# A change to a kernel

A Trainium2 kernel in Tile. Each change is traced through the code before it is run; then its result is given, and at the end why.

## The inputs

From the reference program:

~~~python
D_MODEL = 1024
BATCH = 1
SEQ = 512
DEPTH = 2
RET_HEAD_DIM = 128
RET_WIDTH = D_MODEL // 2
RET_HEADS = RET_WIDTH // RET_HEAD_DIM
HGRN_HEAD_DIM = 128
HGRN_WIDTH = D_MODEL - RET_WIDTH
HGRN_HEADS = HGRN_WIDTH // HGRN_HEAD_DIM
MIX_WIDTH = RET_WIDTH + HGRN_WIDTH
IN_WIDTHS = [RET_WIDTH] * 4 + [HGRN_WIDTH] * 5
IN_COLS = sum(IN_WIDTHS)
RET_CHUNK = 128
HGRN_CHUNK = 64
ROPE_BASE = 10000.0
N_EXPERTS = 16
CAPACITY_FACTOR = 2
EXPERT_FF = 1024
NORM_EPS = 1e-6
kernel_name = "hymba_style_retention_hgrn2_expert_choice_encoder"
_drawn_inputs = setup_inputs
def setup_inputs(seed: int = 0) -> dict:
    key = jax.random.key(seed)
    ks = jax.random.split(key, 14)
    f32 = jnp.float32
    x = jax.random.normal(ks[0], (BATCH, SEQ, D_MODEL), f32)
    norm1_g = 1.0 + 0.02 * jax.random.normal(ks[1], (DEPTH, D_MODEL), f32)
    w_in = jax.random.normal(ks[2], (DEPTH, D_MODEL, IN_COLS), f32) * D_MODEL ** -0.5
    ret_norm_g = 1.0 + 0.02 * jax.random.normal(ks[3], (DEPTH, RET_WIDTH), f32)
    hgrn_norm_g = 1.0 + 0.02 * jax.random.normal(ks[4], (DEPTH, HGRN_WIDTH), f32)
    w_out = jax.random.normal(ks[5], (DEPTH, MIX_WIDTH, D_MODEL), f32) * MIX_WIDTH ** -0.5
    lower_bounds = 0.1 * jax.random.normal(ks[6], (DEPTH, HGRN_WIDTH), f32)
    norm2_g = 1.0 + 0.02 * jax.random.normal(ks[7], (DEPTH, D_MODEL), f32)
    w_router = jax.random.normal(ks[8], (DEPTH, D_MODEL, N_EXPERTS), f32) * D_MODEL ** -0.5
    w_gate = jax.random.normal(ks[9], (DEPTH, N_EXPERTS, D_MODEL, EXPERT_FF), f32) * D_MODEL ** -0.5
    w_up = jax.random.normal(ks[10], (DEPTH, N_EXPERTS, D_MODEL, EXPERT_FF), f32) * D_MODEL ** -0.5
    w_down = jax.random.normal(ks[11], (DEPTH, N_EXPERTS, EXPERT_FF, D_MODEL), f32) * EXPERT_FF ** -0.5
    final_norm_g = 1.0 + 0.02 * jax.random.normal(ks[12], (D_MODEL,), f32)
    return {"x": x, "norm1_g": norm1_g, "w_in": w_in, "ret_norm_g": ret_norm_g,
            "hgrn_norm_g": hgrn_norm_g, "w_out": w_out, "lower_bounds": lower_bounds,
            "norm2_g": norm2_g, "w_router": w_router, "w_gate": w_gate, "w_up": w_up,
            "w_down": w_down, "final_norm_g": final_norm_g}
def setup_inputs(seed=0):
    import zlib
    import numpy as np
    out = dict(_drawn_inputs(seed))
    spreads = {}
    factors = {'ret_norm_g': 8.966,
     'hgrn_norm_g': 8.664,
     'lower_bounds': 7.022,
     'final_norm_g': 8.324,
     'norm2_g': 4.857}
    for name, (base, spread) in spreads.items():
        noise = np.random.default_rng([zlib.crc32(name.encode()), seed]).standard_normal(out[name].shape)
        drawn = base * np.exp(spread * noise) if base else spread * noise
        out[name] = __import__('jax').numpy.asarray(drawn.astype(out[name].dtype))
    for name, factor in factors.items():
        out[name] = (out[name] * factor).astype(out[name].dtype)
    return out
~~~

## The kernel

This version passes the check below. Parts that the changes do not touch are left out, as marked.

~~~python
from collections import deque
from contextlib import ExitStack
import numpy as np
import concourse.bass as bass
import concourse.tile as tile
from concourse import mybir
F32 = mybir.dt.float32
F32R = mybir.dt.float32r
BF = mybir.dt.bfloat16
U8 = mybir.dt.uint8
AF = mybir.ActivationFunctionType
OP = mybir.AluOpType
P = 128
S = 512
D = 1024
NT = S // P
ND = D // P
NH = 4
DEPTH = 2
NE = 16
CAP = 64
EPS = 1e-6
LEVELS = (1, 2, 4, 8, 16, 32, 64)
N_SLOTS = 21
PIECES = ((0, 512), (512, 256), (768, 256))
# ... lines 26 to 39 left out
    scale = P ** -0.5
# ... lines 41 to 55 left out
class Kernel:
    def __init__(self, ctx, tc, a, out, depth=DEPTH, dump=None):
        self.tc, self.nc, self.a, self.out = tc, tc.nc, a, out
        self.depth, self.dump = depth, dump or {}
        pool = lambda name, bufs, **k: ctx.enter_context(tc.tile_pool(name=name, bufs=bufs, **k))
# ... lines 61 to 73 left out
    def slot(self, shape, dt=F32):
        if not self.free:
            raise MemoryError(f"no slot: {[t.name for _, t in self.owner.values()]} {list(self.loaded)}")
        i = self.free.popleft()
        self.n += 1
        t = self.sp.tile([P] + list(shape), dt, tag=f"s{i}", name=f"s{i}_{self.n}")
        self.owner[id(t)] = (i, t)
        return t
    def put(self, *tiles):
        for t in tiles:
            i, _ = self.owner.pop(id(t))
            self.free.append(i)
    def tmp2(self, dt=F32, shape=(512,)):
        self.n += 1
        return self.t2.tile([P] + list(shape), dt, tag="t2", name=f"t2_{self.n}")
    def tmp4(self, shape=(1024,), dt=F32):
        self.n += 1
        return self.t4.tile([P] + list(shape), dt, tag="t4", name=f"t4_{self.n}")
    def small(self, shape, dt=F32, tag=None, bufs=None):
        self.n += 1
        tag = tag or "sm" + "x".join(map(str, shape))
        return self.sm.tile([P] + list(shape), dt, tag=tag, name=f"sm_{self.n}", bufs=bufs)
    def pj(self):
        self.n += 1
        return self.ps.tile([P, 512], F32, tag="pj", name=f"pj_{self.n}", bufs=4)
    def pb(self):
        self.n += 1
        return self.ps.tile([P, 512], F32, tag="pb", name=f"pb_{self.n}", bufs=4)
    def plan(self):
        a = self.a
        for l in range(self.depth):
            for g in self.GROUPS:
                for j in range(2):
                    self.wq.append((("in", l, g, j), a["w_in"][l, j * 512:(j + 1) * 512, g * 512:(g + 1) * 512]
# ... lines 108 to 112 left out
            for q in range(NE // 2):
# ... lines 114 to 118 left out
                if q < NE // 2 - 1:
                    for j in range(4):
                        for e in (2 * q, 2 * q + 1):
                            self.wq.append((("w_down", l, e, j), a["w_down"][l, e, j * 256:(j + 1) * 256, :]
                                            .rearrange("(k p) c -> p k c", p=P), [2, 1024]))
                else:
                    for i, (lo, n) in enumerate(PIECES):
                        m = 1024 // n
                        for j in range(ND // m):
                            self.wq.append((("w_down", l, i, j),
                                            [a["w_down"][l, e, j * m * P:(j + 1) * m * P, lo:lo + n]
                                             .rearrange("(k p) c -> p k c", p=P) for e in (2 * q, 2 * q + 1)],
                                            [2, m, n]))
    def pump(self, reserve=0, until=None, ahead=99, kinds=None):
        while self.wq and (kinds is None or self.wq[0][0][0] in kinds or until is not None) and ((len(self.free) > reserve and len(self.loaded) < ahead
                              and self.early() < self.EARLY) or until is not None):
            key, src, shape = self.wq.popleft()
            t = self.slot(shape)
            for i, part in enumerate(src if isinstance(src, list) else [src]):
                self.nc.sync.dma_start(t[:, i] if isinstance(src, list) else t, part)
            self.loaded[key] = t
            if key == until:
                return
    def early(self):
        return sum(1 for k in self.loaded if k[1] > self.layer)
    def take(self, key):
        if key not in self.loaded:
            self.pump(until=key)
        return self.loaded.pop(key)
    def consts(self):
        nc, a, cp = self.nc, self.a, self.cp
        self.rows = self.tmp2(shape=(P,))[:16]
        nc.sync.dma_start(self.rows, a["norm1_g"].rearrange("l (h p) -> (l h) p", p=P))
        self.ident = cp.tile([P, P], F32, name="ident")
        nc.sync.dma_start(self.ident, a["ident"])
        self.eps = cp.tile([P, 1], F32, name="eps")
        nc.vector.memset(self.eps, EPS)
        self.root()
        self.pick = cp.tile([P, 2, 32], F32, name="pick")
# ... lines 158 to 160 left out
    def norm_gain(self):
        nc = self.nc
        pt = self.pb()
        nc.tensor.transpose(pt[:, :16], self.rows, self.ident[:16, :16])
        self.cols1 = self.cp.tile([P, 16], F32, name="cols1")
        nc.vector.tensor_copy(self.cols1, pt[:, :16])
    def more_consts(self):
        nc, a, cp = self.nc, self.a, self.cp
        q = nc.gpsimd
        rows = self.tmp2(shape=(P,))[:40]
        r = 0
        for nm in ("ret_norm_g", "hgrn_norm_g", "lower_bounds", "norm2_g"):
            n = 16 if nm == "norm2_g" else 8
            q.dma_start(rows[r:r + n], a[nm].rearrange("l (h p) -> (l h) p", p=P))
            r += n
        pt = self.pb()
        nc.tensor.transpose(pt[:, :40], rows, self.ident[:40, :40])
        self.cols = cp.tile([P, 40], F32, name="cols")
        nc.vector.tensor_copy(self.cols, pt[:, :40])
        self.lmask = cp.tile([P, len(LEVELS), P], U8, name="lmask")
        lm = self.tmp4([len(LEVELS), P])
        q.dma_start(lm, a["lmask"])
        nc.gpsimd.tensor_copy(self.lmask, lm)
        for nm, shape in (("slots", [CAP]), ("slotcol", [1]), ("fold", [NE]), ("dec_k", [NH, 2])):
            t = cp.tile([P] + shape, F32, name=nm)
            setattr(self, nm, t)
            q.dma_start(t, a[nm])
        u = self.tmp2(shape=(P,))
        q.dma_start(u, a["upto"])
        self.upto, self.all = cp.tile([P, P], BF, name="upto"), cp.tile([P, P], BF, name="all")
        nc.gpsimd.tensor_copy(self.upto, u)
        nc.gpsimd.memset(self.all, 1.0)
        self.lower_bound()
    def lower_bound(self):
        nc, cp = self.nc, self.cp
        lb = cp.tile([P, 8, 4], F32, name="lbwork")
        l0, l1 = self.cols[:, 16:20], self.cols[:, 20:24]
        v = nc.vector
        v.tensor_tensor(lb[:, 0], l0, l1, op=OP.max)
        v.tensor_tensor(lb[:, 1], l0, lb[:, 0], op=OP.subtract)
        v.tensor_tensor(lb[:, 2], l1, lb[:, 0], op=OP.subtract)
        nc.scalar.activation(lb[:, 1:3], lb[:, 1:3], AF.Exp)
        v.tensor_tensor(lb[:, 3], lb[:, 1], lb[:, 2], op=OP.add)
# ... lines 204 to 206 left out
        v.tensor_tensor(lb[:, 5], lb[:, 1], lb[:, 2], op=OP.add)
        v.tensor_tensor(lb[:, 6], lb[:, 5], lb[:, 1], op=OP.subtract)
        v.tensor_scalar(lb[:, 7], lb[:, 6], -1.0, 1.0, op0=OP.mult, op1=OP.add)
        self.lb, self.omlb = lb[:, 6], lb[:, 7]
    def view(self, t, off, dims):
        return bass.AP(tensor=t.tensor, offset=t.offset + off, ap=[list(t.ap[0])] + [list(d) for d in dims])
    def squares(self, tt, part, lo, n, engine):
        nc = self.nc
        hv, s = self.h[tt // 2][:, tt % 2, lo:lo + n], self.ss[:, part, tt:tt + 1]
        junk = self.tmp2(BF)[:, :n]
        if engine is nc.scalar:
            nc.scalar.activation(junk, hv, AF.Square, accum_out=s)
        else:
            nc.vector.scalar_tensor_tensor(junk, hv, 1.0, hv, op0=OP.mult, op1=OP.mult, accum_out=s)
    def new_squares(self):
        self.ss = self.small([3, NT], tag="ss", bufs=2)
    def root(self):
        self.nc.scalar.activation(self.small([1], tag="root", bufs=1), self.eps, AF.Sqrt)
    def rstd(self, a, b, out=None):
        nc, v = self.nc, self.nc.vector
        w = self.small([4, NT], tag="rstd")[:, :, a:b]
        out = w[:, 3] if out is None else out
        v.scalar_tensor_tensor(w[:, 0], self.ss[:, 0, a:b], D * EPS, self.ss[:, 1, a:b], op0=OP.add, op1=OP.add)
        nc.scalar.activation(w[:, 1], w[:, 0], AF.Sqrt, scale=1.0 / D)
        v.reciprocal(w[:, 1], w[:, 1])
        v.tensor_tensor(w[:, 2], w[:, 1], w[:, 1], op=OP.mult)
        v.scalar_tensor_tensor(w[:, 2], w[:, 2], -0.5 / D, w[:, 0], op0=OP.mult, op1=OP.mult)
        v.scalar_tensor_tensor(out, w[:, 2], 1.5, w[:, 1], op0=OP.add, op1=OP.mult)
        return out
    def load_h(self, src):
        self.h = [self.slot([2, D]) for _ in range(2)]
        for tt in range(NT):
            self.nc.sync.dma_start(self.h[tt // 2][:, tt % 2], src[:, tt])
    def begin(self, l):
        self.mix_layer, self.nsplit, self.parts, self.wo = l, 0, {}, {}
        self.mH, self.mL = [None] * 2, [None] * 2
        self.xg = [self.slot([4, S]) for _ in range(2)]
    def turn_in(self, ks, banks):
        for tt in range(NT):
            for k, pt in zip(ks, banks):
                self.nc.tensor.transpose(pt[:, tt * P:(tt + 1) * P], self.h[tt // 2][:, tt % 2, k * P:(k + 1) * P],
                                         self.ident)
    def gain_in(self, ks, banks, engines):
        nc = self.nc
        for k, pt, e in zip(ks, banks, engines):
            x, g = self.xg[k // 4][:, k % 4], self.cols1[:, 8 * self.mix_layer + k:8 * self.mix_layer + k + 1]
            if e is nc.scalar:
                e.activation(x, pt, AF.Copy, scale=g)
            else:
                e.tensor_scalar(x, pt, g, None, op0=OP.mult)
    def norm1(self, l):
        nc, v = self.nc, self.nc.vector
        if l == 0:
            self.begin(0)
            self.new_squares()
            for tt in range(NT):
                self.squares(tt, 0, 0, 512, nc.scalar)
                self.squares(tt, 1, 512, 512, v)
            self.norm_gain()
            banks = [self.pb() for _ in range(4)] + [self.pj() for _ in range(4)]
            self.turn_in(range(ND), banks)
        r = self.rstd(0, NT)
        if l == 0:
            self.gain_in((0, 1, 2, 4, 3, 5, 6, 7), [banks[k] for k in (0, 1, 2, 4, 3, 5, 6, 7)],
                         (nc.scalar, v, nc.scalar, v, nc.scalar, v, nc.scalar, v))
        else:
            for tt in range(NT):
                nc.sync.dma_start(self.hd[:, tt], self.h[tt // 2][:, tt % 2])
        self.put(*self.h)
        pr = self.pb()
        for tt in range(NT):
            nc.tensor.matmul(pr[:, tt * P:(tt + 1) * P], lhsT=r[:, tt:tt + 1].to_broadcast([P, P]), rhs=self.ident,
                             start=True, stop=True)
        self.xH = [self.slot([4, S], F32R) for _ in range(2)]
        self.xL = [self.slot([4, S], F32R) for _ in range(2)]
        for k in range(ND):
            H, L = self.xH[k // 4][:, k % 4], self.xL[k // 4][:, k % 4]
            x = self.xg[k // 4][:, k % 4]
            v.tensor_tensor(x, x, pr, op=OP.mult)
            nc.scalar.activation(H, x, AF.Copy)
            (nc.gpsimd if k % 2 else v).tensor_tensor(L, x, H, op=OP.subtract)
            if k in (1, 3):
                self.split(k // 2)
        self.put(*self.xg)
    WAIT, RATE = 4, 0.7
    EARLY = 5
    BUDGET = (1.0, 1.0, 1.0, 1.0, 2.2, 1.2)
    GROUPS = (4, 5, 6, 7, 0, 1, 2, 3, 8)
    def split(self, upto):
        nc = self.nc
        while self.nsplit <= min(upto, 4 * len(self.GROUPS) - 1):
            i = self.nsplit
            self.nsplit += 1
            g, j, jj = self.GROUPS[i // 4], i % 4 // 2, i % 2
            if jj == 0:
                self.raw = self.take(("in", self.mix_layer, g, j))
            part = self.slot([2, 2, 512], F32R)
            wh, low = part[:, 0], part[:, 1]
            src = self.raw[:, 2 * jj:2 * jj + 2]
            nc.scalar.activation(wh, src, AF.Copy)
            e = nc.gpsimd if self.GROUPS[i // 4] in (7, 2) and i % 2 else nc.vector
            e.tensor_tensor(low, src, wh, op=OP.subtract)
            self.parts[i] = part
            if jj:
                self.put(self.raw)
    def proj(self, n, natural, evacuate):
        nc = self.nc
        pg = [self.pj() for _ in range(4)]
        for q in range(4):
            self.split(4 * n + q + 1)
            part = self.parts.pop(4 * n + q)
            wh, low = part[:, 0], part[:, 1]
            for c in range(4):
                cs = slice(c * P, (c + 1) * P)
                for k2 in range(2):
                    k = 2 * q + k2
                    H, L = wh[:, k2], low[:, k2]
                    xh, xl = self.xH[k // 4][:, k % 4], self.xL[k // 4][:, k % 4]
                    if natural:
                        ops = ((xh[:, cs], H), (xh[:, cs], L), (xl[:, cs], H))
                    else:
                        ops = ((H[:, cs], xh), (H[:, cs], xl), (L[:, cs], xh))
                    for i, (lhsT, rhs) in enumerate(ops):
                        nc.tensor.matmul(pg[c], lhsT=lhsT, rhs=rhs, start=(k == 0 and i == 0),
                                         stop=(k == ND - 1 and i == 2))
                if q == 3:
                    evacuate(c, pg[c])
                if c == 3:
                    self.put(part)
                yield
    def forget(self, l, d, c, ps):
        nc = self.nc
        F, K = self.F[c // 2][:, c % 2, d], self.K[c // 2][:, c % 2, d]
        nc.scalar.activation(F, ps, AF.Sigmoid)
        nc.scalar.activation(K, ps, AF.Sigmoid, scale=-1.0)
        if l > 0:
            lb, om = self.lb[:, c:c + 1], self.omlb[:, c:c + 1]
            nc.vector.tensor_scalar(F, F, om, lb, op0=OP.mult, op1=OP.add)
            nc.vector.tensor_scalar(K, K, om, None, op0=OP.mult)
    def silu_q(self, c, ps):
        nc = self.nc
        if c == 0:
            self.q = self.slot([NH, S])
        sg = self.tmp2()
        nc.scalar.activation(sg, ps, AF.Sigmoid)
        nc.vector.scalar_tensor_tensor(self.q[:, c], ps, P ** -0.5, sg, op0=OP.mult, op1=OP.mult)
    def copy_out(self, name, c, ps):
        if c == 0:
            setattr(self, name, self.slot([NT, 512]))
        self.nc.scalar.activation(getattr(self, name)[:, c], ps, AF.Copy)
    def gate_out(self, name, row, c, ps):
        nc = self.nc
        if c == 0:
            setattr(self, name, self.slot([NH, S]))
        sg = self.tmp2()
        nc.scalar.activation(sg, ps, AF.Sigmoid)
        nc.vector.scalar_tensor_tensor(getattr(self, name)[:, c], ps, self.cols[:, row + c:row + c + 1], sg,
                                       op0=OP.mult, op1=OP.mult)
    def rotate(self, name, c, ps):
        nc = self.nc
        if c == 0:
            setattr(self, name, self.slot([NH, S]))
        dst = getattr(self, name)[:, c]
        sw = self.tmp2()
        nc.scalar.activation(sw[0:64], ps[64:128], AF.Copy)
        nc.scalar.activation(sw[64:128], ps[0:64], AF.Copy)
        nc.vector.tensor_tensor(dst, ps, self.rope[:, 0], op=OP.mult)
        nc.gpsimd.tensor_tensor(sw, sw, self.rope[:, 1], op=OP.mult)
        nc.vector.tensor_tensor(dst, dst, sw, op=OP.add)
    def level_keys(self, kt, k0, m):
        kv = kt.rearrange("p (j two i) -> p j two i", two=2, i=m)
        for e in range(2):
            src = k0[:, 1 - e].rearrange("p (j two i) -> p j two i", two=2, i=m)[:, :, e]
            self.nc.scalar.activation(kv[:, :, e], src, AF.Copy)
        return kt
    def hgrn_pair(self, hp):
        nc, v = self.nc, self.nc.vector
        heads = (2 * hp, 2 * hp + 1)
        F, K = self.F[hp], self.K[hp]
        Q = self.slot([2, 2, S])
        AT, T, Tn, kd, kt, B = {}, {}, {}, {}, {}, {}
        for c in heads:
            hh = c % 2
            B[c] = self.slot([4, S])
            kd[c], AT[c], Tn[c] = B[c][:, 0], B[c][:, 2].rearrange("p (b t) -> p b t", b=NT), B[c][:, 3]
            v.tensor_tensor(kd[c], K[:, hh, 0], K[:, hh, 1], op=OP.add)
            v.tensor_tensor(Q[:, hh], F[:, hh], self.q[:, None, c].to_broadcast([P, 2, S]), op=OP.mult)
            kt[c] = self.level_keys(B[c][:, 1], K[:, hh], 1)
            T[c] = (F[:, hh], S)
            yield 1.75
        for c in heads:
            sc = self.pb().rearrange("p (b t) -> p b t", b=NT)
            for b in range(NT):
                bs = slice(b * P, (b + 1) * P)
                nc.tensor.matmul(sc[:, b], lhsT=kd[c][:, bs], rhs=self.q[:, c, bs], start=True, stop=True)
            v.tensor_tensor(AT[c], sc, self.ident[:, None, :].to_broadcast([P, NT, P]), op=OP.mult)
            yield 0.65
        for n, m in enumerate(LEVELS):
            J = S // (2 * m)
            for c in heads:
                hh = c % 2
                q0, k0 = Q[:, hh], K[:, hh]
                sc = self.pb().rearrange("p (b t) -> p b t", b=NT)
                for b in range(NT):
                    qv = self.view(q0, b * P, [[2 * m, P // (2 * m)], [S + m, 2], [1, m]])
# ... lines 412 to 423 left out
                n2 = S // (2 * m)
                dst, ds = (Tn[c], n2) if n % 2 == 0 else (F[:, hh], S)
                te = bass.AP(tensor=t.tensor, offset=to, ap=[list(t.ap[0]), [ts, 2], [2, J]])
                td = bass.AP(tensor=t.tensor, offset=to + 1, ap=[list(t.ap[0]), [ts, 2], [2, J]])
                dv = bass.AP(tensor=dst.tensor, offset=dst.offset, ap=[list(dst.ap[0]), [ds, 2], [1, J]])
                nc.gpsimd.tensor_tensor(dv, te, td, op=OP.mult)
                T[c] = (dst, ds)
                yield 1.9
        W = {}
        for c in heads:
            part = lambda x: x[:, :3 * P].rearrange("p (b t) -> p b t", b=3)
            W[c] = [part(B[c][:, 0]), part(B[c][:, 1]), part(F[:, c % 2, 0]), part(F[:, c % 2, 1])]
        for c in heads:
            hh = c % 2
            for d in range(2):
                pk = self.pb().rearrange("p (b t) -> p b t", b=NT)
                for i in range(3):
                    b = i + 1 - d
                    nc.tensor.transpose(pk[:, i], K[:, hh, d, b * P:(b + 1) * P], self.ident)
                nc.scalar.activation(W[c][d], pk[:, :3], AF.Copy)
            yield 0.4
        for c in heads:
            t, ts = T[c]
            self.states(W[c], self.v2, c, lambda d, b: t[:, d * ts + b:d * ts + b + 1])
            yield 1.0
        for c in heads:
            hh = c % 2
            if self.oh is None:
                self.oh = self.slot([NH, S])
            po = self.tile_outputs(W[c], self.v2, c, AT[c], Q[:, hh, 0, :3 * P], Q[:, hh, 1, P:])
            yield 0.5
            nc.scalar.activation(self.oh[:, c], po, AF.Copy)
            self.put(B[c])
        self.put(F, K, Q)
    def states(self, W, val, c, decay):
        nc, v = self.nc, self.nc.vector
        for d in (1, 0):
            pu = self.pb().rearrange("p (b t) -> p b t", b=NT)
            for i in range(3):
                b = i + 1 - d
                nc.tensor.matmul(pu[:, i], lhsT=W[d][:, i], rhs=val[:, b, c * P:(c + 1) * P], start=True, stop=True)
            st = W[2 + d]
            order = (0, 1, 2) if d else (2, 1, 0)
            nc.scalar.activation(st[:, order[0]], pu[:, order[0]], AF.Copy)
            for i0, i in zip(order, order[1:]):
                b = i + 1 - d
                v.scalar_tensor_tensor(st[:, i], st[:, i0], decay(d, b), pu[:, i], op0=OP.mult, op1=OP.add)
    def tile_outputs(self, W, val, c, AT, qb, qf):
        nc = self.nc
        po = self.pb()
        for b in range(NT):
            ops = [(val[:, b, c * P:(c + 1) * P], AT[:, b])]
            if b > 0:
                ops.append((W[3][:, b - 1], qf[:, (b - 1) * P:b * P]))
            if b < NT - 1:
                ops.append((W[2][:, b], qb[:, b * P:(b + 1) * P]))
            for i, (lhsT, rhs) in enumerate(ops):
                nc.tensor.matmul(po[:, b * P:(b + 1) * P], lhsT=lhsT, rhs=rhs, start=(i == 0), stop=(i == len(ops) - 1))
        return po
    def hgrn(self):
        for hp in range(2):
            yield from self.hgrn_pair(hp)
        self.put(self.q, self.v2)
    def head_rstd(self):
        nc = self.nc
        pn = self.pb()
        for c in range(NH):
            nc.tensor.matmul(pn[32 * c:32 * c + 32], lhsT=self.pick[:, 0], rhs=self.rsq[c], start=True, stop=c > 0)
        nc.tensor.matmul(pn[:32], lhsT=self.pick[:, 1], rhs=self.hsq, start=False, stop=True)
        self.rr = self.tmp2()
        nc.scalar.activation(self.rr, pn, AF.Sqrt, scale=1.0 / P, bias=self.eps)
        yield 1.0
        nc.vector.reciprocal(self.rr, self.rr)
        yield 3.3
    def row(self, r):
        pt = self.pb()
        g = 32 * (r // 32)
        self.nc.tensor.matmul(pt, lhsT=self.view(self.ident[g:g + 32], r, [[0, P]]), rhs=self.rr[g:g + 32], start=True,
                              stop=True)
        return pt
    def retention(self):
# ... lines 505 to 510 left out
        W, X, AT = {}, {}, {}
        def keys(c):
            sc, pk = self.pb().rearrange("p (b t) -> p b t", b=NT), self.pb().rearrange("p (b t) -> p b t", b=NT)
            X[c] = self.slot([4, 3, P])
            W[c], AT[c] = [X[c][:, i] for i in range(4)], self.tmp2(shape=(NT, P))
            for b in range(NT):
                bs = slice(b * P, (b + 1) * P)
                nc.tensor.transpose(pk[:, b], self.rk[:, c, bs], self.ident)
                nc.tensor.matmul(sc[:, b], lhsT=self.rk[:, c, bs], rhs=self.rq[:, c, bs], start=True, stop=True)
            for d in range(2):
                nc.scalar.activation(W[c][d], pk[:, 1 - d:4 - d], AF.Copy, scale=self.dec_k[:, c, 1 - d:2 - d])
            nc.vector.tensor_tensor(AT[c], sc, dec_in[:, c, None].to_broadcast([P, NT, P]), op=OP.mult)
        def states(c):
            g = float((1.0 - 2.0 ** (-5.0 - c)) ** P)
            self.states(W[c], self.rv, c, lambda d, b: g)
            q = self.rq[:, c].rearrange("p (b t) -> p b t", b=NT)
            for d in range(2):
                nc.gpsimd.tensor_tensor(W[c][d], q[:, d:d + 3], dec_q[:, c, 1 - d, None].to_broadcast([P, 3, P]),
                                        op=OP.mult)
        def out(c):
            zb, zf = (W[c][d].rearrange("p b t -> p (b t)") for d in range(2))
            po = self.tile_outputs(W[c], self.rv, c, AT[c], zb, zf)
            nc.scalar.activation(self.ro[:, c], po, AF.Copy)
            self.rsq[c] = AT[c].rearrange("p b t -> p (b t)")
            nc.scalar.activation(self.rsq[c], po, AF.Square)
            self.put(X[c])
# ... lines 537 to 568 left out
    def mix_out(self, row, c, ps):
# ... lines 570 to 577 left out
        for i in (c - 1, c) if c == NH - 1 else (c - 1,):
            if i >= 0:
                H, L = self.mH[1][:, i], self.mL[1][:, i]
# ... lines 581 to 595 left out
    def lead(self, gen, side=None, budget=0.0):
        credit = 0.0
        for _ in gen:
            self.pump(0, ahead=2, kinds=("in", "out"))
            credit += budget
            while side is not None and credit > 0.0:
                cost = next(side, None)
                if cost is None:
                    break
                credit -= cost
    def mixer(self, l):
        nc = self.nc
        self.norm1(l)
        self.rope = self.tmp4([2, S])
        nc.sync.dma_start(self.rope, self.a["rope"])
        self.lead(self.proj(0, False, self.silu_q))
        if l == 0:
            self.more_consts()
        self.F = [self.slot([2, 2, S]) for _ in range(2)]
        self.K = [self.slot([2, 2, S]) for _ in range(2)]
        for n, d in ((1, 1), (2, 0)):
            self.lead(self.proj(n, False, lambda c, ps: self.forget(l, d, c, ps)))
        self.oh = None
        self.hsq = self.t2.tile([P, S], F32, name=f"hsq{l}", tag="tn", bufs=1)
        hg = self.hgrn()
        B = self.BUDGET
        self.lead(self.proj(3, True, lambda c, ps: self.copy_out("v2", c, ps)), hg, B[0])
        for n, nm in ((4, "rq"), (5, "rk")):
            self.lead(self.proj(n, False, lambda c, ps: self.rotate(nm, c, ps)), hg, B[n - 3])
        self.lead(self.proj(6, True, lambda c, ps: self.copy_out("rv", c, ps)), hg, B[3])
        for _ in hg:
            pass
        wo = self.wout_split(l)
        def eighth():
            yield from self.retention()
            for _ in range(4):
                yield next(wo)
        side = eighth()
        self.lead(self.proj(7, False, lambda c, ps: self.gate_out("rg", 4 * l, c, ps)), side, B[4])
        for _ in side:
            pass
        def ninth():
            yield from self.norms()
            yield from wo
        side = ninth()
        self.lead(self.proj(8, False, lambda c, ps: self.mix_out(8 + 4 * l, c, ps)), side, B[5])
        for _ in side:
            pass
        self.put(*self.xH, *self.xL, self.oh)
        self.load_h(self.hd if l > 0 else self.xv)
        self.pump(0)
        self.output(l)
    def output(self, l):
# ... lines 649 to 653 left out
        rows = self.t2.tile([P, S], F32, tag="tn", name=f"rows{l}", bufs=1)
# ... lines 655 to 657 left out
        def step(credit):
            while work and next(work[0], True):
                work.popleft()
            while self.later and credit > 0.0:
                cost = next(self.later[0], None)
                if cost is None:
                    self.later.popleft()
                else:
                    credit -= cost
            return min(credit, 0.0)
        credit = 0.0
        for tt, f in ((0, 0), (1, 0), (0, 1), (1, 1), (2, 0), (2, 1), (3, 0), (3, 1)):
            ts, fs = slice(tt * P, (tt + 1) * P), slice(f * 512, (f + 1) * 512)
            po = self.pj()
            for k in range(ND):
                xh, xl = mH[k // 4][:, k % 4, ts], mL[k // 4][:, k % 4, ts]
                H, L = (w[:, k % 4] for w in self.wo[f, k // 4])
# ... lines 675 to 691 left out
    def turn(self, tt, f):
        nc = self.nc
        if f == 0:
            self.hT[tt] = self.tmp4([ND, P])
        pt = self.pb()
        for k in range(4):
            nc.tensor.transpose(pt[:, k * P:(k + 1) * P],
                                self.h[tt // 2][:, tt % 2, (4 * f + k) * P:(4 * f + k + 1) * P], self.ident)
        nc.scalar.activation(self.hT[tt][:, 4 * f:4 * f + 4], pt.rearrange("p (k t) -> p k t", k=4), AF.Copy)
        yield
    def router_weights(self, l):
        nc = self.nc
        self.g2 = self.cols[:, 24 + 8 * l:32 + 8 * l]
        raw = self.tmp2(shape=(ND, NE))
        nc.gpsimd.dma_start(raw, self.a["w_router"][l].rearrange("(k p) e -> p k e", p=P))
        self.wr = self.small([ND, 32], tag="wr", bufs=1)
        nc.gpsimd.memset(self.wr, 0.0)
        nc.gpsimd.tensor_tensor(self.wr[:, :, :NE], raw, self.g2[:, :, None].to_broadcast([P, ND, NE]), op=OP.mult)
    def affinity(self, tt):
# ... lines 711 to 713 left out
        pt = self.pb()[:, :P]
# ... lines 715 to 727 left out
        nc.scalar.activation(a, pl, AF.Exp, scale=r, bias=mx[:, 0:1], accum_out=mx[:, 1:2])
# ... lines 729 to 732 left out
        for _ in range(self.WAIT if tt < NT - 1 else 1):
            yield
        pt = self.pb()[:NE, :P]
# ... lines 736 to 739 left out
        if tt == 3:
            self.later.append(self.largest(best[:, 0, :CAP], pt))
            yield
        nc.scalar.activation(self.aff[:, tt * P:(tt + 1) * P], pt, AF.Copy)
        if tt == 1:
            self.later.append(self.largest(best[:, 0, :CAP], self.aff[:, :2 * P]))
        elif tt == 2:
            self.later.append(self.largest(best[:, 1, :CAP], best[:, 0]))
    def largest(self, dst, src):
        v = self.nc.vector
        w = self.tmp2()[:NE, :src.shape[1]]
        for i in range(CAP // 8):
            m8 = dst[:, 8 * i:8 * i + 8]
            v.max(m8, src)
            if i < CAP // 8 - 1:
                v.match_replace(w, m8, src, -1.0)
            src = w
            yield 0.25 + src.shape[1] / 400
    def select(self, l):
        nc, v = self.nc, self.nc.vector
        best = self.best
        a, b = best[:, 1, :CAP], best[:, 0, :CAP]
        last = self.small([1], tag="last", bufs=1)[:NE]
        v.tensor_tensor(a, a, self.view(b, CAP - 1, [[-1, CAP]]), op=OP.max)
        v.tensor_reduce(last, a, axis=mybir.AxisListType.X, op=OP.min)
        pt = self.pb()[:, :NE]
        nc.tensor.transpose(pt, last.to_broadcast([NE, P]), self.ident[:NE, :NE])
        G = self.small([2, NT, NE], BF, tag="G", bufs=1)
        edge = pt[:, None, :].to_broadcast([P, NT, NE])
        v.tensor_tensor(G[:, 0], self.affN, edge, op=OP.is_gt)
        v.tensor_tensor(G[:, 1], self.affN, edge, op=OP.is_equal)
        c = self.small([3, 2, NE], BF, tag="c", bufs=1)
        v.tensor_tensor(c[:, 0], G[:, :, 0], G[:, :, 1], op=OP.add)
        v.tensor_tensor(c[:, 1], c[:, 0], G[:, :, 2], op=OP.add)
        v.tensor_tensor(c[:, 2, 0], c[:, 1, 0], G[:, 0, 3], op=OP.add)
        pc = self.pb()[:, :2 * NT * NE].rearrange("p (a t e) -> p a t e", a=2, t=NT)
        mm = lambda o, w, x, start=False, stop=False: nc.tensor.matmul(o, lhsT=w, rhs=x, start=start, stop=stop)
        mm(pc, self.upto, G, start=True)
        mm(pc[:, :, 1], self.all, G[:, :, 0])
        mm(pc[:, :, 2], self.all, c[:, 0])
        mm(pc[:, :, 3], self.all, c[:, 1])
        mm(pc[:, 1], self.all, c[:, 2, 0, None].to_broadcast([P, NT, NE]), stop=True)
        pos = self.small([2, NT, NE], tag="posN", bufs=1)
        v.tensor_tensor(pos, G, pc, op=OP.mult)
        self.posN = pos[:, 0]
        v.scalar_tensor_tensor(self.posN, pos[:, 0], -1.0, pos[:, 1], op0=OP.add, op1=OP.add)
    def positions(self, l):
        nc = self.nc
        pt = self.pb()
        for tt in range(NT):
            nc.tensor.transpose(pt[:NE, tt * P:(tt + 1) * P], self.posN[:, tt], self.ident)
        nc.scalar.activation(self.pos, pt[:NE], AF.Copy)
    def gather(self, q):
        nc, v = self.nc, self.nc.vector
        oh = self.tmp2(shape=(NT, 2, CAP))
        for tt in range(NT):
            for e in range(2):
                v.tensor_scalar(oh[:, tt, e], self.slots, self.posN[:, tt, 2 * q + e:2 * q + e + 1],
                                self.r2[:, tt:tt + 1], op0=OP.is_equal, op1=OP.mult)
        yield
        xe = self.tmp4([ND, P])
        self.xe[q] = xe
        for k in range(0, ND, 2):
            pt = self.pb()
            for i in range(2):
                for tt in range(NT):
# ... lines 806 to 808 left out
            v.tensor_tensor(xe[:, k:k + 2], pt[:, :2 * P].rearrange("p (k c) -> p k c", k=2),
                            self.g2[:, k:k + 2, None].to_broadcast([P, 2, P]), op=OP.mult)
            yield
    def pair_rows(self, out, q, rows, at):
        for e in range(2):
            col = self.view(self.ident[at:at + NE], at + 2 * q + e, [[0, CAP]])
            self.nc.tensor.matmul(out[e * CAP:(e + 1) * CAP], lhsT=col, rhs=rows, start=True, stop=True)
    def where(self, q):
        nc, v = self.nc, self.nc.vector
        pp = self.pb()
        self.pair_rows(pp, q, self.pos, 32)
        ohT = self.tmp2(F32R)
        v.tensor_scalar(ohT, pp, self.slotcol, None, op0=OP.is_equal)
        pa = self.pb()
        self.pair_rows(pa, q, self.aff, 0)
        gate = self.small([1], tag="gate")
        junk = self.tmp2()
        v.scalar_tensor_tensor(junk, pa, 1.0, ohT, op0=OP.mult, op1=OP.mult, accum_out=gate)
        return ohT, gate
    def expert_pair(self, l, q, gather, before):
        nc, v = self.nc, self.nc.vector
        final = q == NE // 2 - 1
        xe = self.xe[q]
        pg = [self.pj() for _ in range(4)]
        for j in range(4):
            for n, nm in enumerate(("w_gate", "w_up")):
                W = [self.take((nm, l, 2 * q + e, j)) for e in range(2)]
                for k2 in range(2):
                    k = 2 * j + k2
                    for f in range(2):
                        for e in range(2):
                            nc.tensor.matmul(pg[n + 2 * f][e * CAP:(e + 1) * CAP], lhsT=xe[:, k, e * CAP:(e + 1) * CAP],
                                             rhs=W[e][:, k2, f * 512:(f + 1) * 512], start=(k == 0),
                                             stop=(k == ND - 1))
                self.put(*W)
                if q == 1 and j == n == 0:
                    self.acc = [self.slot([2, D]) for _ in range(2)]
                self.pump(0)
            if j == 0:
# ... lines 848 to 855 left out
            if q == 0:
                next(self.first, None)
        hid, hT = self.tmp4(), self.tmp4([ND, P])
        for f in range(2):
            hv = hid[:, f * 512:(f + 1) * 512]
            sg = self.tmp2()
            nc.scalar.activation(sg, pg[2 * f], AF.Sigmoid)
            v.tensor_tensor(sg, sg, pg[2 * f], op=OP.mult)
            v.tensor_tensor(hv, sg, pg[2 * f + 1], op=OP.mult)
        for _ in gather:
            pass
        for f in range(2):
            pt = self.pb()
            for k in range(4):
                nc.tensor.transpose(pt[:, k * P:(k + 1) * P], hid[:, (4 * f + k) * P:(4 * f + k + 1) * P], self.ident)
            nc.scalar.activation(hT[:, 4 * f:4 * f + 4], pt.rearrange("p (k c) -> p k c", k=4), AF.Copy)
        yH, yL = [], []
        def weigh(lo, n, py):
            if lo == 0:
                yH.append(self.tmp4(dt=F32R))
                yL.append(self.tmp4(dt=F32R))
            cs = slice(lo, lo + n)
            nc.scalar.activation(yH[0][:, cs], py, AF.Copy, scale=gate)
            v.scalar_tensor_tensor(yL[0][:, cs], py, gate, yH[0][:, cs], op0=OP.mult, op1=OP.subtract)
        def spread(tt, lo, n):
            cs = slice(lo, lo + n)
            pc = self.pb()[:, :n]
            for y in yH[0], yL[0]:
                nc.tensor.matmul(pc, lhsT=ohT[:, tt * P:(tt + 1) * P], rhs=y[:, cs], start=(y is yH[0]), stop=(y is yL[0]))
            dst = (self.h if q >= NE // 2 - 2 else self.acc)[tt // 2][:, tt % 2, cs]
            if q == 0:
                nc.scalar.activation(dst, pc, AF.Copy)
            else:
                v.tensor_tensor(dst, dst, pc, op=OP.add)
        def rest():
            for tt in range(NT):
                for f in range(2):
                    spread(tt, f * 512, 512)
                    yield
        if final:
            last = l == self.depth - 1
            if last:
                self.final_gain()
            else:
                self.begin(l + 1)
                self.split(1)
            self.root()
            self.new_squares()
            for i, (lo, n) in enumerate(PIECES):
                py = self.pb()[:, :n]
                m = 1024 // n
                for j in range(ND // m):
                    W = self.take(("w_down", l, i, j))
                    for k2 in range(m):
                        k = m * j + k2
                        for e in range(2):
                            nc.tensor.matmul(py[e * CAP:(e + 1) * CAP], lhsT=hT[:, k, e * CAP:(e + 1) * CAP],
                                             rhs=W[:, e, k2], start=(k == 0), stop=(k == ND - 1))
                    self.put(W)
                    self.pump(0)
                    if i > 0 and j == 1 and not last:
                        self.turn_pieces(i - 1)
                    if i > 0 and j == 0:
                        for tt in range(NT):
                            spread(tt, *PIECES[i - 1])
                            self.squares(tt, i - 1, *PIECES[i - 1], nc.scalar)
                            if last and i == 1:
                                nc.gpsimd.tensor_tensor(self.ys[tt // 2][:, tt % 2, :PIECES[0][1]], self.h[tt // 2][:, tt % 2, :PIECES[0][1]],
                                                        self.gf[:, :PIECES[0][1]], op=OP.mult)
                weigh(lo, n, py)
            v.tensor_tensor(self.ss[:, 0], self.ss[:, 0], self.ss[:, 1], op=OP.add)
            for tt in range(NT):
                spread(tt, lo, n)
                self.squares(tt, 1, lo, n, nc.scalar)
            if not last:
                self.turn_pieces(len(PIECES) - 1)
            return iter(())
        py = [self.pb() for _ in range(2)]
        for j in range(4):
            W = [self.take(("w_down", l, 2 * q + e, j)) for e in range(2)]
            for k2 in range(2):
                k = 2 * j + k2
                for f in range(2):
                    for e in range(2):
                        nc.tensor.matmul(py[f][e * CAP:(e + 1) * CAP], lhsT=hT[:, k, e * CAP:(e + 1) * CAP],
                                         rhs=W[e][:, k2, f * 512:(f + 1) * 512], start=(k == 0), stop=(k == ND - 1))
            self.put(*W)
            self.pump(0)
        if q == NE // 2 - 2:
            for tt in range(NT):
                hv = self.h[tt // 2][:, tt % 2]
                nc.gpsimd.tensor_tensor(hv, hv, self.acc[tt // 2][:, tt % 2], op=OP.add)
            self.put(*self.acc)
            self.pump(0)
        for f in range(2):
            weigh(f * 512, 512, py[f])
        return rest()
    def turn_pieces(self, i):
        lo, n = PIECES[i]
        ks = range(lo // P, (lo + n) // P)
        banks = [self.pj() for _ in ks]
        self.turn_in(ks, banks)
        self.gain_in(ks, banks, [(self.nc.scalar, self.nc.vector)[k % 2] for k in ks])
    def ffn(self, l):
        self.select(l)
        self.xe = {}
        self.first = self.gather(0)
        next(self.first)
        next(self.first)
        rest = iter(())
        n = NE // 2
        for q in range(n):
            rest = self.expert_pair(l, q, self.gather(q + 1) if q + 1 < n else iter(()), rest)
    def final_gain(self):
        self.gf = self.slot([2, D])[:, 0]
        row = self.a["final_norm_g"]
        self.nc.gpsimd.dma_start(self.gf, bass.AP(tensor=row.tensor, offset=row.offset, ap=[[0, P], [1, D]]))
        self.ys = [self.slot([2, D]) for _ in range(2)]
    def final(self):
        nc = self.nc
        out = self.out.rearrange("b (t p) d -> p (b t) d", p=P)
        n = PIECES[0][1]
        for b in range(0, NT, 2):
            r = self.rstd(b, b + 2)
            for tt in (b, b + 1):
                y, h = self.ys[tt // 2][:, tt % 2], self.h[tt // 2][:, tt % 2]
                rt = r[:, tt - b:tt - b + 1]
                nc.scalar.activation(y[:, :n], y[:, :n], AF.Copy, scale=rt)
                nc.vector.scalar_tensor_tensor(y[:, n:], h[:, n:], rt, self.gf[:, n:], op0=OP.mult, op1=OP.mult)
                nc.sync.dma_start(out[:, tt], y)
    def body(self):
        self.plan()
        self.xv = self.a["x"].rearrange("b (t p) d -> p (b t) d", p=P)
        self.hd = self.dp.tile([S, D], F32, name="hd").rearrange("(t p) d -> p t d", p=P)
        self.consts()
        self.load_h(self.xv)
        self.pump(0, ahead=2)
        for l in range(self.depth):
            self.layer = l
            self.mixer(l)
            if "mix" in self.dump and l == self.depth - 1:
                self.final_gain()
                for tt in range(NT):
                    nc = self.nc
                    nc.gpsimd.tensor_tensor(self.ys[tt // 2][:, tt % 2, :512], self.h[tt // 2][:, tt % 2, :512],
                                            self.gf[:, :512], op=OP.mult)
                break
            self.ffn(l)
        self.final()
_INS = ["x", "norm1_g", "w_in", "ret_norm_g", "hgrn_norm_g", "w_out", "lower_bounds", "norm2_g", "w_router",
        "w_gate", "w_up", "w_down", "final_norm_g"]
def body(tc, a, out, **kw):
    with ExitStack() as ctx:
        k = Kernel(ctx, tc, a, out, **kw)
        ctx.enter_context(tc.manual_schedule())
        k.body()
def kernel(**inputs):
# ... lines 1013 to 1018 left out
    for n, v in host.items():
        arrays[f"in_{n}_dram"] = v
        aps[n] = nc.dram_tensor(f"in_{n}_dram", v.shape, mybir.dt.from_np(v.dtype), kind="ExternalInput").ap()
    out = nc.dram_tensor("out_0_dram", (1, S, D), F32, kind="ExternalOutput").ap()
    with tile.TileContext(nc) as tc:
        body(tc, aps, out)
    r = run_bass_kernel_spmd(nc, [arrays], core_ids=[0])
    return r.results[0]["out_0_dram"]
~~~

## The check

Each version is built for the chip and then run in the instruction-level simulator with its race detector on. The run must end, and the outputs must be finite and agree with the reference within bounds. A version can fail by a data race, a semaphore race, a deadlock, NaN or inf, wrong values, a read of memory that it has not written, or a refusal by the build. The simulator fills memory that was never written with NaN and refuses most reads of bytes that still belong to an earlier tile. Tile gives a tile its slot at its first write; tiles of one tag take their slots in the order in which the code first writes them, while other ready work may be reordered; a deadlock over slots is found when the kernel is built. The race detector takes semaphore waits and drains, with what follows from them, as order. Queue order serves between TensorE's matmuls and transposes, except in the row-tile case below; on another engine it does not order a compute instruction's write after an earlier compute instruction's read, whatever the distance. It also counts as data races, when nothing orders them, two engines on one PSUM bank and 32-partition quadrant, reads included; two matmuls from different row tiles of one tiling mode into one bank and quadrant; and two Pool instructions in which different Q7 cores both read or both write the same 16 partitions, the cores being counted from each operand's start partition. A wait on an engine's compute instruction covers its earlier compute instructions. Most reads of SBUF or PSUM bytes last written under another tensor's name are refused, padding included.

## Change 1, to the kernel above

~~~diff
--- before.py
+++ after.py
@@ -240,39 +240,40 @@
     def begin(self, l):
         self.mix_layer, self.nsplit, self.parts, self.wo = l, 0, {}, {}
         self.mH, self.mL = [None] * 2, [None] * 2
-        self.xg = [self.slot([4, S]) for _ in range(2)]
+        self.turned = {}
     def turn_in(self, ks, banks):
         for tt in range(NT):
             for k, pt in zip(ks, banks):
                 self.nc.tensor.transpose(pt[:, tt * P:(tt + 1) * P], self.h[tt // 2][:, tt % 2, k * P:(k + 1) * P],
                                          self.ident)
-    def gain_in(self, ks, banks, engines):
-        nc = self.nc
-        for k, pt, e in zip(ks, banks, engines):
-            x, g = self.xg[k // 4][:, k % 4], self.cols1[:, 8 * self.mix_layer + k:8 * self.mix_layer + k + 1]
-            if e is nc.scalar:
-                e.activation(x, pt, AF.Copy, scale=g)
-            else:
-                e.tensor_scalar(x, pt, g, None, op0=OP.mult)
+        self.turned.update(zip(ks, banks))
+    def gain1(self, k):
+        return self.cols1[:, 8 * self.mix_layer + k:8 * self.mix_layer + k + 1]
+    def evacuate_turned(self, k, x, engine):
+        if engine is self.nc.scalar:
+            engine.activation(x, self.turned[k], AF.Copy, scale=self.gain1(k))
+        else:
+            engine.tensor_scalar(x, self.turned[k], self.gain1(k), None, op0=OP.mult)
+        self.turned[k] = (x,)
     def norm1(self, l):
         nc, v = self.nc, self.nc.vector
         if l == 0:
             self.begin(0)
             self.new_squares()
+            self.norm_gain()
+            banks = [self.pj() for _ in range(4)] + [self.pb() for _ in range(4)]
+            self.turn_in(range(ND), banks)
             for tt in range(NT):
                 self.squares(tt, 0, 0, 512, nc.scalar)
                 self.squares(tt, 1, 512, 512, v)
-            self.norm_gain()
-            banks = [self.pb() for _ in range(4)] + [self.pj() for _ in range(4)]
-            self.turn_in(range(ND), banks)
         r = self.rstd(0, NT)
         if l == 0:
-            self.gain_in((0, 1, 2, 4, 3, 5, 6, 7), [banks[k] for k in (0, 1, 2, 4, 3, 5, 6, 7)],
-                         (nc.scalar, v, nc.scalar, v, nc.scalar, v, nc.scalar, v))
+            self.evacuate_turned(4, self.tmp2(), nc.scalar)
         else:
-            for tt in range(NT):
-                nc.sync.dma_start(self.hd[:, tt], self.h[tt // 2][:, tt % 2])
-        self.put(*self.h)
+            for t in self.h:
+                nc.gpsimd.dma_start(self.hd[:, 2 * self.h.index(t):2 * self.h.index(t) + 2], t)
+            self.put(*self.h)
+        self.split(0)
         pr = self.pb()
         for tt in range(NT):
             nc.tensor.matmul(pr[:, tt * P:(tt + 1) * P], lhsT=r[:, tt:tt + 1].to_broadcast([P, P]), rhs=self.ident,
@@ -281,13 +282,18 @@
         self.xL = [self.slot([4, S], F32R) for _ in range(2)]
         for k in range(ND):
             H, L = self.xH[k // 4][:, k % 4], self.xL[k // 4][:, k % 4]
-            x = self.xg[k // 4][:, k % 4]
-            v.tensor_tensor(x, x, pr, op=OP.mult)
+            t = self.turned.pop(k)
+            x = self.tmp2()
+            if isinstance(t, tuple):
+                v.tensor_tensor(x, t[0], pr, op=OP.mult)
+            else:
+                v.scalar_tensor_tensor(x, t, self.gain1(k), pr, op0=OP.mult, op1=OP.mult)
             nc.scalar.activation(H, x, AF.Copy)
             (nc.gpsimd if k % 2 else v).tensor_tensor(L, x, H, op=OP.subtract)
             if k in (1, 3):
                 self.split(k // 2)
-        self.put(*self.xg)
+        if l > 0:
+            self.put(self.xg)
     WAIT, RATE = 4, 0.7
     EARLY = 5
     BUDGET = (1.0, 1.0, 1.0, 1.0, 2.2, 1.2)
@@ -304,7 +310,7 @@
             wh, low = part[:, 0], part[:, 1]
             src = self.raw[:, 2 * jj:2 * jj + 2]
             nc.scalar.activation(wh, src, AF.Copy)
-            e = nc.gpsimd if self.GROUPS[i // 4] in (7, 2) and i % 2 else nc.vector
+            e = nc.gpsimd if self.GROUPS[i // 4] in (7, 2) and i % 2 or i == 0 else nc.vector
             e.tensor_tensor(low, src, wh, op=OP.subtract)
             self.parts[i] = part
             if jj:
@@ -898,7 +904,7 @@
                 self.final_gain()
             else:
                 self.begin(l + 1)
-                self.split(1)
+                self.xg = self.slot([4, S])
             self.root()
             self.new_squares()
             for i, (lo, n) in enumerate(PIECES):
@@ -953,9 +959,10 @@
     def turn_pieces(self, i):
         lo, n = PIECES[i]
         ks = range(lo // P, (lo + n) // P)
-        banks = [self.pj() for _ in ks]
-        self.turn_in(ks, banks)
-        self.gain_in(ks, banks, [(self.nc.scalar, self.nc.vector)[k % 2] for k in ks])
+        self.turn_in(ks, [(self.pb if k > 5 else self.pj)() for k in ks])
+        if i == 1:
+            for k in ks:
+                self.evacuate_turned(k, self.xg[:, k % 4], (self.nc.scalar, self.nc.vector)[k % 2])
     def ffn(self, l):
         self.select(l)
         self.xe = {}
~~~

### Trace

1. Hunks in order.
- `begin`: no longer allocates two `xg` slots; sets `self.turned = {}`.
- `turn_in` now records `turned[k] = bank`. `gain_in` gives way to `gain1` and `evacuate_turned`, which replaces `turned[k]` by `(x,)`.
- `norm1`, layer 0: `norm_gain` and the transposes move ahead of the squares; banks are four `pj` then four `pb`; only k=4 is evacuated early, into a `t2` tile; `h` is no longer put.
- `norm1`, layer 1: two Pool-queue DMAs store `h`, then `put`. Both layers call `split(0)` before `pr`.
- `norm1` product loop: `x` becomes a `t2` tile; it reads either the evacuated tile or the PSUM bank directly; `xg` is put only for l > 0.
- `split`: part 0 subtracts on Pool.
- `expert_pair` final: `split(1)` is replaced by one `xg` slot.
- `turn_pieces`: banks are `pj` for k ≤ 5, `pb` above; only piece 1 is evacuated.

2. Layer 0 banks: is there a bank for `pr`? `norm_gain` takes one `pb`, released by its `tensor_copy` into `cols1`. Banks 0..3 are the four `pj`, banks 4..7 four `pb`; the fourth `pb` takes what `norm_gain` released. `pr = self.pb()` then needs one: `self.evacuate_turned(4, self.tmp2(), nc.scalar)` reads bank 4 and frees it. All eight PSUM banks are in use but nothing cycles, since the squares and `rstd` need no PSUM. The remaining banks are freed by the product loop.

3. Is the k=4 `t2` tile safe? It is written by ScalarE before `pr`, and read at k=4 as `t[0]`; between them come x0..x3 and the new x4. The depth of `t2` is in omitted `__init__` lines. In the retention part four `AT` tiles of that tag stay alive as `rsq` until `head_rstd`, so several live tiles are already held there. No fault is visible.

4. Operand check for `v.scalar_tensor_tensor(x, t, self.gain1(k), pr, ...)`. For every k but the evacuated ones, `t` and `pr` are both tensor inputs in PSUM. The Trainium skill's PSUM page states that a VectorE instruction may take at most one tensor input from PSUM; a second is read as zeros, with no error, on trn2. In layer 0 this hits k=0,1,2,3,5,6,7, starting with k=0: `x = t * g * pr`, both from `pj`/`pb`. On the chip the product would be zero. Whether the build refuses it or the simulator computes it normally cannot be told from the printed lines. It is a real fault of operand legality, and it occurs already in layer 0.

5. Does the previous code ever give two PSUM tensors to one VectorE instruction? The old line was `v.tensor_tensor(x, x, pr, op=OP.mult)` with `x` in SBUF. In `expert_pair`, `v.tensor_tensor(sg, sg, pg[2 * f], ...)` has one; in `states`, `st` is SBUF and `pu` PSUM, the decay a scalar. `largest` has one input. So the form is new here. Its outcome is either a refusal (H), zeros and thus wrong values (F), or no observation.

6. Slot leak: does layer 0 run out? `self.put(*self.h)` is now inside the `else`, while `mixer` still calls `self.load_h(... self.xv)`, which allocates two more. So two of 21 slots stay owned for good, leaving 19.
- Projection 5, before pair 0 ends: xH/xL 4, q 1, F/K 4, Q 1, B 2, v2 1, rq 1 = 14. In its q=0 stretch there are two parts and two loaded weights: 18.
- The visible yields put the first `oh` allocation after steps costing 3.5 + 1.3 + 26.6 + 0.8 + 2.0 = 34.2 credits, that is in the q=0 stretch of projection 5: 19 of 19. It fits if the omitted level lines have no further yield.
- Projection 6 at `rv`: 14 held, one part, two loaded = 17; a new part gives 18, `rv` 19. It fits.
The peaks of `retention`, `norms` and `wout_split` are in omitted lines and are not guessed at.

7. `split` order: `split(0)` makes part 0 and sets `nsplit` to 1; at k=1 `split(0)` does nothing; at k=3 `split(1)` makes part 1 and puts `raw`. Projection 0 at q=0 then asks for `split(1)`, already done. Part 0 on Pool reads `src` and `wh` in SBUF, which Tile orders. The hd DMAs write `hd[:, 0:2]` and `hd[:, 2:4]`, shapes [128, 2, 1024] on both sides, before the layer 1 reload.

8. Layer 0's final expert pair: can `turn_pieces` get its banks? `pj` has `bufs=4`. The pair's `pg` tiles are read by the gate and up arithmetic, so all four come free.
- Piece 0 (0, 512), called at i=1, j=1: ks 0,1,2,3 take four `pj`. `if i == 1` is false, so none is evacuated.
- Piece 1 (512, 256), called at i=2, j=1: ks 4,5. `self.pb if k > 5 else self.pj` picks `pj` twice, a fifth and sixth tile.
- Piece 2 would put ks 6,7 in `pb`.
Who releases a `pj` between pieces 0 and 1? The only readers of `turned[0..3]` are in layer 1's `norm1` loop, `self.turned.pop(k)`, which the code reaches after the whole final pair.

9. Could that loop run ahead? It needs `pr`, whose matmul needs `r = self.rstd(0, NT)`, hence `ss` part 1 with piece 2's squares, hence the last `spread(tt, lo, n)` matmuls. Those need piece 2's `py` and `weigh`, and they follow the transposes for k=4,5 in the code. The transposes of k=4,5 also precede `evacuate_turned(4/5)`, which frees only their own banks. The `h` bytes the transposes read are complete by then, so nothing else is missing.
The cycle is: transpose of k=4 waits for a `pj` slot; the slot waits for the product of k=0; that product waits for `pr`, which TensorE issues after the transpose under `manual_schedule`. `pr` is behind in the TensorE queue.

10. Weighing. The `pj` shortage rests wholly on printed lines: six live tiles against four slots, on every schedule that keeps the written order, found when the kernel is built. The two-PSUM-input product is also certain as code, but its treatment by the build is unknown; if refused at tracing, it would come first as H. Slot exhaustion through the leak depends on omitted lines, with counts that just fit where visible. A wrong value from zeros would need a run, which the build deadlock prevents. The forecast is a deadlock over `pj` at the end of layer 0.

Verdict before the run: it deadlocks (chance of passing: 3 in 100).

### Result

The version was refused by the build.

~~~text
AssertionError: scalar_tensor_tensor: in0 and in1 cannot both be in PSUM; an instruction reads at most one non-scalar input from PSUM (copy one to SBUF first)
  line 1018, in body: k.body()
  line 1002, in body: self.mixer(l)
  line 614, in mixer: self.norm1(l)
  line 290, in norm1: v.scalar_tensor_tensor(x, t, self.gain1(k), pr, op0=OP.mult, op1=OP.mult)
~~~

## Trying a fix

Step 4 found it: line 290 gives `scalar_tensor_tensor` bank `t` as in0 and `pr` as in1, both PSUM; the build refuses. An SBUF copy of `pr` cures every k. Hidden behind it, steps 8 and 9 need `pj` spared for k=4,5, and step 6 needs `h` put.

~~~diff
--- before.py
+++ after.py
@@ -273,5 +273,5 @@
             for t in self.h:
                 nc.gpsimd.dma_start(self.hd[:, 2 * self.h.index(t):2 * self.h.index(t) + 2], t)
-            self.put(*self.h)
+        self.put(*self.h)
         self.split(0)
         pr = self.pb()
@@ -279,4 +279,6 @@
             nc.tensor.matmul(pr[:, tt * P:(tt + 1) * P], lhsT=r[:, tt:tt + 1].to_broadcast([P, P]), rhs=self.ident,
                              start=True, stop=True)
+        rs = self.slot([S])
+        nc.scalar.activation(rs, pr, AF.Copy)
         self.xH = [self.slot([4, S], F32R) for _ in range(2)]
         self.xL = [self.slot([4, S], F32R) for _ in range(2)]
@@ -286,11 +288,12 @@
             x = self.tmp2()
             if isinstance(t, tuple):
-                v.tensor_tensor(x, t[0], pr, op=OP.mult)
+                v.tensor_tensor(x, t[0], rs, op=OP.mult)
             else:
-                v.scalar_tensor_tensor(x, t, self.gain1(k), pr, op0=OP.mult, op1=OP.mult)
+                v.scalar_tensor_tensor(x, t, self.gain1(k), rs, op0=OP.mult, op1=OP.mult)
             nc.scalar.activation(H, x, AF.Copy)
             (nc.gpsimd if k % 2 else v).tensor_tensor(L, x, H, op=OP.subtract)
             if k in (1, 3):
                 self.split(k // 2)
+        self.put(rs)
         if l > 0:
             self.put(self.xg)
@@ -960,5 +963,5 @@
         lo, n = PIECES[i]
         ks = range(lo // P, (lo + n) // P)
-        self.turn_in(ks, [(self.pb if k > 5 else self.pj)() for k in ks])
+        self.turn_in(ks, [(self.pb if k > 3 else self.pj)() for k in ks])
         if i == 1:
             for k in ks:
~~~

Each product now has at most one PSUM input. Four `pj` hold k=0..3; `pb` holds `py` plus k=4,5, then k=6,7 plus `pr`, at most three long-lived tiles of four. The copy costs one slot, returned after the loop, and `h` no longer leaks two. The left-out depth of `t2` is the main risk, likely sufficient because retention already keeps four such tiles; a pass is expected. Chance of passing: 84 in 100.

The patched version passed the check.

The run confirms the patch as a whole; no hunk was tested alone, and it was not run on a chip. It cures the operand fault and keeps the direct bank reads. It gives up one slot during the loop and puts a ScalarE copy of `pr` before every product. "step 6 needs `h` put" overstates: step 6 found a leak whose printed counts fit, so the run does not show that `put` was necessary. "cures every k" is too wide: a k whose product reads an evacuated copy had only `pr` in PSUM and was legal before. The depth of `t2` stands in left-out lines, so that it suffices rests on the run and not on the printed code.

## Why change 1 failed

The deciding rule is the message's own: at most one non-scalar input from PSUM. The Trainium skill's page on PSUM states the same limit for VectorE. The column from `self.gain1(k)` is a scalar operand and does not count. The assertion fires while layer 0's `norm1` is traced, so nothing later is reached.

The earlier line `v.tensor_tensor(x, x, pr, op=OP.mult)` was legal because `gain_in` had moved each bank into `xg` in SBUF.

On a chip. The build refuses this version, so no program exists and nothing reaches a chip.

The trace in hindsight. Step 4 found the right line and rule, then said "Whether the build refuses it or the simulator computes it normally cannot be told", and step 10 ranked the `pj` shortage above it. The check counts a refusal by the build as a failure, and step 10 itself says that a refusal at tracing would come first. The call stands in layer 0's `norm1`, ahead of the final expert pair, so its refusal precedes any scheduling of that pair.

Step 10's "would need a run, which the build deadlock prevents" names the wrong obstacle: the refusal of the operand prevents it. Step 5's "`largest` has one input" is wrong: `v.match_replace(w, m8, src, -1.0)` reads both `m8` and `src`. Its `m8` is a slice of the `best` tile, which `select` combines with an SBUF-style pair of inputs and the build accepts, so the step's conclusion that the form is new still holds.

Steps 8 and 9 count correctly from the print: ks 0 to 3 hold four `pj`, and ks 4 and 5 ask for two more. No run showed that deadlock, since the patched version sends ks 4 and 5 to `pb`.

To carry over. When a change lets a VectorE instruction read a PSUM bank directly instead of an evacuated copy, check where its other tensor input lives. Rank an illegal operand by where its call stands in the code, ahead of slot faults further on.
